# A change to a kernel

A Trainium2 kernel in Tile for eight cores. Each change is traced through the code before it is run; then its result is given, and at the end why.

## The inputs

From the reference program:

~~~python
D_MODEL = 1024
BATCH = 1
SEQ = 2048
DEPTH = 1
CHUNK = 64
MIX_WIDTH = D_MODEL
RWKV_WIDTH = 512
RWKV_HEAD = 64
RWKV_HEADS = RWKV_WIDTH // RWKV_HEAD
DECAY_LORA = 64
AAA_LORA = 64
GATE_LORA = 128
SGU_WIDTH = MIX_WIDTH - RWKV_WIDTH
SGU_GROUPS = 8
SGU_BLOCK = 2 * CHUNK
RWKV_IN = 3 * RWKV_WIDTH + DECAY_LORA + AAA_LORA + GATE_LORA
IN_WIDTH = RWKV_IN + 2 * SGU_WIDTH
MEM_LEN = 256
XA_HEADS = 4
XA_HEAD_DIM = D_MODEL // XA_HEADS
D_FF = ((8 * D_MODEL // 3 + 255) // 256) * 256
RMS_EPS = 1e-6
LN_EPS = 1e-5
LNX_EPS = 64e-5
kernel_name = "hybrid_rwkv7_gmlp_memxattn_block"
~~~

The reference program's inputs, by name, type and shape, before any split over the cores:

~~~text
x: bfloat16 [1, 2048, 1024]
mem: bfloat16 [1, 256, 1024]
norm1_g: bfloat16 [1, 1024]
w_in: bfloat16 [1, 1024, 2816]
shift_mu: bfloat16 [1, 1792]
w0: bfloat16 [1, 512]
w_lora_up: bfloat16 [1, 64, 512]
a0: bfloat16 [1, 512]
a_lora_up: bfloat16 [1, 64, 512]
g_lora_up: bfloat16 [1, 128, 512]
k_k: bfloat16 [1, 512]
k_a: bfloat16 [1, 512]
r_k: bfloat16 [1, 8, 64]
lnx_w: bfloat16 [1, 512]
lnx_b: bfloat16 [1, 512]
sgu_ln_w: bfloat16 [1, 512]
sgu_ln_b: bfloat16 [1, 512]
w_spatial: bfloat16 [1, 8, 128, 128]
b_spatial: bfloat16 [1, 8, 128]
w_out: bfloat16 [1, 1024, 1024]
norm2_g: bfloat16 [1, 1024]
mem_norm_g: bfloat16 [1, 1024]
wq_x: bfloat16 [1, 1024, 1024]
wk_x: bfloat16 [1, 1024, 1024]
wv_x: bfloat16 [1, 1024, 1024]
wo_x: bfloat16 [1, 1024, 1024]
norm3_g: bfloat16 [1, 1024]
w_gate: bfloat16 [1, 1024, 2816]
w_up: bfloat16 [1, 1024, 2816]
w_down: bfloat16 [1, 2816, 1024]
norm_f_g: bfloat16 [1024]
~~~

## The kernel

This version passes the check below. Parts that the changes do not touch are left out, as marked.

~~~python
import ml_dtypes
import numpy as np
from concourse import bass, mybir
from concourse.replica_groups import get_cc_xor_peer_info
AF = mybir.ActivationFunctionType
ALU = mybir.AluOpType
BF, HF, F32 = mybir.dt.bfloat16, mybir.dt.float16, mybir.dt.float32
AX = mybir.AxisListType
GROUPS = [list(range(8))]
ES = 0.6065306597126334
PX = dict(g1=(8, 8))
PA = dict(mu=(0, 14), a0=(14, 4), k_k=(18, 4), k_a=(22, 4))
PB = dict(r_k=(0, 4), lnx_w=(4, 4), lnx_b=(8, 4), g2=(12, 8))
def input_shard_spec():
    quad = ("core_a", "core_b")
    return {
        "mem": (None, "hbm", None),
        "wq_x": (None, None, quad),
        "wk_x": (None, None, quad),
        "wv_x": (None, None, quad),
        "wo_x": (None, quad, None),
    }
# ... lines 23 to 42 left out
def kernel(tc, ins, outs):
# ... lines 44 to 50 left out
    def enter(c):
        ctx.append(c)
        return c.__enter__()
    ps_pool = enter(tc.psum_pool(name="ps", bufs=6))
    cp = enter(tc.sbuf_pool(name="cp", bufs=1))
    def psum(shape=(128, 512), dt=F32):
        return ps_pool.tile(list(shape), dt, name="ps", tag="ps")
    LOW = 1500
    def quick(f, *a, **k):
        with tc.high_priority(offset=LOW + 900):
            return f(*a, **k)
    def psf(shape=(128, 512), dt=F32):
        return ps_pool.tile(list(shape), dt, name="pf", tag="pf", bufs=2)
    def P(shape, dt, name, pool=None, **k):
        return (pool or cp).tile(list(shape), dt, name=name, **k)
    wp = enter(tc.sbuf_pool(name="wp", bufs=2))
    rw = enter(tc.sbuf_pool(name="rw", bufs=1))
    sp = enter(tc.sbuf_pool(name="sp", bufs=1))
    def R(shape, dt, name, **k):
        return rw.tile(list(shape), dt, name=name, **k)
    onesr = R([1, 128], BF, "onesr")
    nc.gpsimd.memset(onesr[:], 1.0)
    E1 = R([128, 4, 4, 66], BF, "E1")
    nc.gpsimd.memset(E1[:, :, :, 0:1], 1.0)
    ones = P([128, 128], F32, "ones")
    nc.vector.memset(ones[:], 1.0)
# ... lines 77 to 91 left out
    def load_par(tile_, tab, nm, src, eng):
        o, n = tab[nm]
        eng.dma_start(out=tile_[o:o + n, :], in_=src.rearrange("(c p) -> c p", p=128))
    load_par(parX, PX, "g1", ins["norm1_g"][0], nc.gpsimd)
    for nm, src in (("mu", "shift_mu"), ("a0", "a0"), ("k_k", "k_k"), ("k_a", "k_a")):
        load_par(parA, PA, nm, ins[src][0], nc.gpsimd)
    wkv = P([128, 8, 1024], BF, "wkv", tag="A")
    wrg = P([128, 8, 768], BF, "wrg", tag="B")
# ... lines 100 to 114 left out
    MASKA = cst[:, 448:576]
    LM = [cst[:, 576 + 64 * i:640 + 64 * i] for i in range(6)]
    LMT0 = cst[:, 960:1024]
    IND = cst[:, 1024:1026]
    UBD = cst[:, 1026:1154]
    nhalf = P([128, 16], F32, "nhalf")
    nc.vector.memset(nhalf[:], -0.5)
    idh = P([128, 128], HF, "idh")
    def nosync(later, first):
        tc.add_manual_dep(later.ins, first.ins.name, mybir.DependencyInfo(mybir.DependencyClass.NoSync, mybir.DependencyReason.DATA))
    def rms_rstd(src, n, name, pool, eps=1e-6, after=None):
        junk = pool.tile([128, 1024], BF, name="junk", tag="junk")
        ss = pool.tile([128, 1], F32, name="ss", tag="ss")
        sq = nc.scalar.activation(junk[0:n, :], src, AF.Square, accum_out=ss[0:n, :])
        if after is not None:
            nosync(sq, after)
        ms = pool.tile([128, 1], F32, name="ms", tag="ms")
        nc.vector.tensor_scalar(ms[0:n, :], ss[0:n, :], 1.0 / 1024, eps, ALU.mult, ALU.add)
        rs = pool.tile([128, 1], F32, name=name)
        nc.gpsimd.tensor_tensor(rs[0:n, :], ms[0:n, :], nhalf[0:n, 0:1], op=ALU.pow)
        return rs
    xnT = P([128, 8, 258], HF, "xnT")
    x2 = P([128, 2, 1024], F32, "x2")
    zz = ones[:].bitcast(BF)
    order = {}
    def seq(eng, ins_):
        if eng in order:
            nosync(ins_, order[eng])
        order[eng] = ins_
        return ins_
    wz = psf()
    def warm(n):
        for _ in range(n):
            seq("P", mm(wz[:].rearrange("p (a b) -> p a b", a=2), lhsT=zz[:, 0:128], rhs=zz.unsqueeze(1).to_broadcast([128, 2, 256]), start=True, stop=True))
    warm(17)
    def norm_xn(src, rs, g, pre=None):
        xn = wp.tile([128, 1024], HF, name="xn", tag="xn")
        for e in range(2):
            sl = slice(e * 512, e * 512 + 512)
            if g is None:
                if e:
                    nc.scalar.activation(xn[:, sl], src[:, sl], AF.Identity, scale=rs[:])
                else:
                    nc.vector.tensor_scalar(xn[:, sl], src[:, sl], rs[:], None, ALU.mult)
            elif pre is not None and not e:
                nc.scalar.activation(xn[:, sl], pre[:], AF.Identity, scale=rs[:])
            else:
                nc.vector.scalar_tensor_tensor(xn[:, sl], src[:, sl], rs[:], g[:, sl], ALU.mult, ALU.mult)
        return xn
    def norm_T(src, n, rs, g, dst_fn, name, ps_fn=psum, behind=None, pre=None):
        return rows_T(norm_xn(src, rs, g, pre), dst_fn, ps_fn, behind)
    def rows_T(xn, dst_fn, ps_fn=psum, behind=None):
        tp = [ps_fn((128, 4, 128), HF) for _ in range(2)]
        for k in range(8):
            t = tr(tp[k // 4][:, k % 4, :], xn[:, k * 128:(k + 1) * 128], idh[:])
            if behind is not None:
                nosync(t, behind)
        dst_fn(tp)
# ... lines 173 to 175 left out
    for i in range(2):
        xns.append(wp.tile([128, 1024], HF, name="xn", tag="xn"))
        mss.append(wp.tile([128, 1], F32, name="ms", tag="ms"))
        rs1.append(wp.tile([128, 1], F32, name=f"rs1_{i}"))
    def sq_x(i):
        junk = wp.tile([128, 1024], BF, name="junk", tag="junk")
        ss = wp.tile([128, 1], F32, name="ss", tag="ss")
        seq("A", nc.scalar.activation(junk[:], xt[:, i, :], AF.Square, scale=1.0 / 32, accum_out=ss[:]))
        return ss
    def rs_x(i, ss):
        seq("V", nc.vector.tensor_scalar(mss[i][:], ss[:], 1e-6, None, ALU.add))
        seq("G", nc.gpsimd.tensor_tensor(rs1[i][:], mss[i][:], nhalf[:, 0:1], op=ALU.pow))
    def xg_(i, sl):
        seq("V", nc.vector.tensor_tensor(xg[i][:, sl], xt[:, i, sl], gbc[:, sl], op=ALU.mult))
# ... lines 190 to 210 left out
    seq("A", nc.scalar.activation(xns[0][:, hi], xg[0][:, hi], AF.Identity, scale=rs1[0][:]))
    seq("G", nc.gpsimd.tensor_tensor(rsp[:], xms[:], nhalf[:, 0:1], op=ALU.pow))
    tp0 = [psum((128, 4, 128), HF) for _ in range(2)]
    warm(4)
# ... lines 215 to 234 left out
    def prms(nm):
        tab, t = (PA, pvA) if nm in PA else (PB, pvB)
        o, n = tab[nm]
        return t[:, o:o + n]
    def prm(nm, i):
        return prms(nm)[:, i:i + 1]
# ... lines 241 to 260 left out
    def wcol(c, k):
        if 4 <= c < 12:
            return wkv[:, k, (c - 4) * 128:(c - 3) * 128]
        c = c if c < 4 else c - 8
        return wrg[:, k, c * 128:(c + 1) * 128]
    def zchunk(c, dst, filler=False):
        ps = psf() if filler else psum()
        for k in range(8):
            mm(ps[:, 0:257], lhsT=wcol(c, k), rhs=xnT[:, k, 0:257], start=(k == 0), stop=(k == 7))
        tmp = wp.tile([128, 256], F32, name="ztmp", tag="w1f" if filler else "w1")
        go = quick if c < 4 or c == 13 else (lambda f, *a, **k: f(*a, **k))
        go(nc.scalar.activation, tmp[:], ps[:, 1:257], AF.Identity, scale=omu[:, c:c + 1])
        go(nc.vector.scalar_tensor_tensor, dst, ps[:, 0:256], prm("mu", c), tmp[:], ALU.mult, ALU.add)
# ... lines 274 to 280 left out
    DT = R([128, 4, 4], F32, "DT")
# ... lines 282 to 287 left out
    AR = R([128, 4, 2, 4, 64], BF, "AR")
    al = R([128, 4, 4, 64], BF, "al", tag="al")
    be = R([128, 4, 4, 64], BF, "be")
# ... lines 291 to 294 left out
    AB = R([128, 2, 2, 2, 2, 64], BF, "AB")
    RB = R([128, 2, 2, 2, 2, 64], BF, "RB")
    AK = R([128, 2, 2, 2, 2, 64], BF, "AK", tag="cum")
    RK = R([128, 2, 2, 2, 2, 64], BF, "RK")
    M = [R([128, 8, 64], BF, f"M{g}") for g in range(2)]
    MT = [R([128, 8, 64], BF, f"MT{g}", tag=("T1", "T01")[g]) for g in range(2)]
    X = [R([128, 8, 64], BF, f"X{g}") for g in range(2)]
    XT = [R([128, 8, 64], BF, f"XT{g}") for g in range(2)]
# ... lines 303 to 305 left out
    def lmb(m, n=8):
        return m.unsqueeze(1).to_broadcast([128, n, 64])
# ... lines 308 to 316 left out
    def gate_a(g):
        for j in (2 * g, 2 * g + 1):
            psa = psum()
            mm(psa[:, 0:256], lhsT=lora[64:128, j * 128:(j + 1) * 128], rhs=h12[64:128, :], start=True, stop=True)
            nc.scalar.activation(tha[:, j, :], psa[:, 0:256], AF.Tanh, scale=0.5, bias=ha0[:, j:j + 1])
        nc.vector.tensor_scalar(tha[:, 2 * g:2 * g + 2, :], tha[:, 2 * g:2 * g + 2, :], 0.5, 0.5, ALU.mult, ALU.add)
    def decay(g):
        js = slice(2 * g, 2 * g + 2)
        pcu = psum()
        for j2 in range(2):
            for tau in range(2):
                mm(pcu[:, j2 * 256 + tau * 128:j2 * 256 + tau * 128 + 128],
                   lhsT=lwt[:, tau, (2 * g + j2) * 128:(2 * g + j2 + 1) * 128], rhs=UBD, start=True, stop=True)
        pcv = pcu[:].rearrange("p (j c t) -> p j c t", j=2, c=4)
        nc.scalar.activation(E1[:, js, :, 1:65], pcv, AF.Exp, scale=-0.5 * ES)
        nc.scalar.activation(E3[:, js], pcv, AF.Exp, scale=0.5 * ES)
        nc.vector.tensor_copy(DT[:, js], E1[:, js, :, 64])
    def k_norm(g):
        for j in (2 * g, 2 * g + 1):
# ... lines 336 to 338 left out
            else:
                nc.gpsimd.tensor_tensor(ksq[:, j, :], kap[:, j, :], kap[:, j, :], op=ALU.mult)
        pn = psum()
        for tau in range(2):
# ... lines 343 to 398 left out
    def half(t, lev, odd):
        return t.rearrange("p u (n two b) -> p u n two b", two=2, b=2 ** lev)[:, :, :, odd, :]
# ... lines 401 to 426 left out
    for g in range(2):
        js = slice(2 * g, 2 * g + 2)
        for j in (2 * g, 2 * g + 1):
            nc.gpsimd.tensor_scalar(k2[:, j, :], tha[:, j, :], hka[:, j:j + 1], oka[:, j:j + 1], ALU.mult, ALU.add)
        nc.gpsimd.tensor_tensor(k2[:, js, :], k2[:, js, :], kT[:, js, :], op=ALU.mult)
        nc.gpsimd.tensor_tensor(kt[:, js], v4(k2)[:, js], E3[:, js], op=ALU.mult)
    for g in range(2):
        js = slice(2 * g, 2 * g + 2)
        db = DT[:, js, :].unsqueeze(3).to_broadcast([128, 2, 4, 64])
        nc.gpsimd.tensor_tensor(beh[:, js], be[:, js], db, op=ALU.mult)
        nc.gpsimd.tensor_tensor(kth[:, js], kt[:, js], db, op=ALU.mult)
    RHS = R([128, 2, 2, 2, 2, 128], BF, "RHS", tag="RHS")
    bht = R([128, 2, 4, 128], BF, "bht")
# ... lines 440 to 490 left out
    brk = sp.tile([128, 4, 128], BF, name="brk")
    nc.gpsimd.tensor_tensor(brk[:], BONES.unsqueeze(1).to_broadcast([128, 4, 128]), prms("r_k").unsqueeze(2).to_broadcast([128, 4, 128]), op=ALU.mult)
    with tc.high_priority(offset=-LOW):
        tw = psf((128, 8, 128), BF)
        for g in range(8):
            nc.tensor.transpose(tw[:, g, :], wsr[:, g, :], I128)
        quick(nc.scalar.copy, wsT[:], tw[:])
        nc.gpsimd.affine_select(out=wsT[:], in_=wsT[:], pattern=[[0, 8], [1, 128]], compare_op=ALU.is_ge, fill=0.0, base=0, channel_multiplier=-1)
    with tc.high_priority(offset=-LOW):
        for j in range(4):
# ... lines 501 to 506 left out
    for d_, nm in ((wk, "wk_x"), (wv, "wv_x"), (wq, "wq_x"), (wo, "wo_x")):
        nc.sync.dma_start(out=d_, in_=ins[nm][0].rearrange("(k p) n -> p k n", p=128))
    rsm = rms_rstd(memt[:], 128, "rsm", wp, after=mem_after)
    xnm = norm_xn(memt[:], rsm, mgb)
    bsp = sp.tile([8, 2, 128], BF, name="bsp")
    for i in range(2):
        nc.sync.dma_start(out=bsp[:, i, :], in_=ins["b_spatial"][0])
    lwb = sp.tile([128, 2, 512], BF, name="lwb")
    nc.sync.dma_start(out=lwb[:, 0, :], in_=ins["sgu_ln_w"][0:1, :].to_broadcast([128, 512]))
    nc.sync.dma_start(out=lwb[:, 1, :], in_=ins["sgu_ln_b"][0:1, :].to_broadcast([128, 512]))
    sel = sp.tile([8, 4, 128], BF, name="sel")
    nc.gpsimd.memset(sel[:], 1.0)
    nc.gpsimd.affine_select(out=sel[:].rearrange("g j (a b) -> g j a b", a=2), in_=sel[:].rearrange("g j (a b) -> g j a b", a=2),
                            pattern=[[-2, 4], [-1, 2], [0, 64]], compare_op=ALU.is_equal, fill=0.0, base=0, channel_multiplier=1)
    Z = R([128, 2, 2, 2, 2, 128], BF, "Z")
# ... lines 522 to 532 left out
    for c in range(4):
        nc.gpsimd.tensor_tensor(Dg[:, c], I2.unsqueeze(1).to_broadcast([128, 4, 64]), DT[:, :, c:c + 1].to_broadcast([128, 4, 64]), op=ALU.mult)
    PT = R([128, 4, 4, 64], BF, "PT", tag="kth")
    T1 = R([128, 4, 128], BF, "T1", tag="T1")
# ... lines 537 to 541 left out
    Q = R([128, 3, 4, 64], F32, "Q")
# ... lines 543 to 596 left out
    Sall = R([128, 8, 4, 64], BF, "Sall", tag="Sall")
    nc.gpsimd.memset(Sall[:, 0], 0.0)
    wout = P([128, 8, 1024], BF, "wout", tag="B")
    nc.scalar.copy(wout[:, 0, 0:1], send[:, 0, 0:1])
# ... lines 601 to 610 left out
    def mm(*a, **k):
        i_ = nc.tensor.matmul(*a, **k)
        if tail[0] is not None:
            nosync(i_, tail[0])
        tail[0] = i_
        return i_
    def tr(*a):
        i_ = nc.tensor.transpose(*a)
        if tail[0] is not None:
            nosync(i_, tail[0])
        tail[0] = i_
        return i_
    def gates():
# ... lines 624 to 634 left out
        for j in range(4):
            pb = psum()
            mm(pb[:, 0:256], lhsT=brk[:, j, :], rhs=k2[:, j, :], start=True, stop=True)
            bo = wp.tile([128, 256], F32, name="bo", tag="w1f")
# ... lines 639 to 648 left out
        def proj(w_, d_):
            pk = psum()
            for d in range(2):
                for k in range(8):
                    mm(pk[:, d * 128:(d + 1) * 128], lhsT=w_[:, k, d * 128:(d + 1) * 128], rhs=mT[:, k, :], start=(k == 0), stop=(k == 7))
                if d:
                    nc.scalar.copy(d_[:], pk[:, 0:256].rearrange("p (a b) -> p a b", a=2))
                yield
# ... lines 657 to 679 left out
    def sgu_ln(tau):
        bst = sp.tile([128, 6], F32, name=f"bst{tau}")
        nosync(nc.vector.bn_stats(bst[:], gvv[:, tau, :]), dve[0])
        mv = sp.tile([128, 2], F32, name=f"mv{tau}")
        nc.vector.bn_aggr(mv[:], bst[:])
        ve = sp.tile([128, 1], F32, name=f"ve{tau}")
        nc.vector.tensor_scalar(ve[:], mv[:, 1:2], 1e-5, None, ALU.add)
        rl = sp.tile([128, 1], F32, name=f"rl{tau}")
        nc.gpsimd.tensor_tensor(rl[:], ve[:], nhalf[:, 0:1], op=ALU.pow)
        vc = sp.tile([128, 512], HF, name=f"vc{tau}")
        nc.vector.tensor_scalar(vc[:], gvv[:, tau, :], mv[:, 0:1], rl[:], ALU.subtract, ALU.mult)
# ... lines 691 to 706 left out
    def v_work():
        for tau in range(2):
            pv2 = psf()
            for k in range(8):
                mm(pv2[:], lhsT=xnT[:, k, 1 + tau * 128:129 + tau * 128], rhs=wins[:, k, 512:1024], start=(k == 0), stop=(k == 7))
                if k < 7:
                    yield
            nc.scalar.activation(gvv[:, tau, :], pv2[:], AF.Gelu_apprx_tanh)
            yield
    def sgu_work():
        for jj in range(2):
            pu = psf()
            for j2 in range(2):
                j = jj * 2 + j2
                for k in range(8):
                    mm(pu[:, j2 * 256:(j2 + 1) * 256], lhsT=wins[:, k, j * 128:128 + j * 128], rhs=xnT[:, k, 1:257], start=(k == 0), stop=(k == 7))
                    if k % 4 == 3 and (j2, k) != (1, 7):
                        yield
            nc.scalar.activation(uT[:, 2 * jj:2 * jj + 2, :], pu[:].rearrange("p (a b) -> p a b", a=2), AF.Gelu_apprx_tanh)
            yield
    def mix_work():
        for j in range(4):
            pmx = psf()
            mm(pmx[:, 0:256], lhsT=sel[:, j, :], rhs=bsp[:].rearrange("g a b -> g (a b)"), start=True, stop=False, skip_group_check=True)
            for tau in range(2):
                for a in range(2):
                    g = 2 * j + a
                    mm(pmx[q64(a), tau * 128:(tau + 1) * 128], lhsT=vn[:, tau, g * 64:(g + 1) * 64], rhs=wsT[:, g, :],
                       start=False, stop=True, skip_group_check=True)
            nc.vector.tensor_tensor(ym[:, 4 + j, :], pmx[:, 0:256], uT[:, j, :], op=ALU.mult)
            yield
# ... lines 738 to 761 left out
    def go(seq):
        for ch in seq:
            if ch.isupper():
                for _ in work[ch.lower()]:
                    pass
            else:
                next(work[ch], None)
    nc.gpsimd.tensor_tensor(k2[:], rT[:], k2[:], op=ALU.mult)
    gT = R([128, 4, 256], HF, "gT", tag="mgb")
    gw = R([128, 4, 256], BF, "gw", tag="ksq")
    gb = R([128, 4, 256], BF, "gb")
    mT = R([128, 8, 128], HF, "mT", tag="E3")
    KT = R([128, 2, 128], HF, "KT")
    VT = R([128, 2, 128], HF, "VT")
# ... lines 776 to 783 left out
    seen = sp.tile([128, 2, 8], F32, name="seen")
# ... lines 785 to 809 left out
    def y_chunks(tau):
        for p in range(2):
            c = tau * 2 + p
            for j in range(4):
                o = (tau * 4 + j) * 64
                for hp in range(2):
                    mm(pY[p][q64(hp), o:o + 64], lhsT=Sc[c][q64(hp), j, :], rhs=R2[q64(hp), j, c, :], start=False, stop=True, skip_group_check=True)
            pyv = pY[p][:, tau * 256:(tau + 1) * 256].rearrange("p (j t) -> p j t", j=4)
            nc.scalar.activation(y2[:, :, tau, p, :], pyv, AF.Square)
            nc.vector.tensor_tensor(yg[:, :, tau, p, :], pyv, gw5[:, tau, p], op=ALU.mult)
    def y_var(tau):
        pvr = psum()
        for j in range(4):
            mm(pvr[:, 2 * j:2 * j + 2], lhsT=y2[:, j, tau].rearrange("p a b -> p (a b)"), rhs=IND, start=True, stop=True)
        vr = wp.tile([128, 8], F32, name="vr", tag="vr")
        nc.vector.tensor_scalar(vr[:], pvr[:, 0:8], 1.0 / 64, 64e-5, ALU.mult, ALU.add)
        vh = wp.tile([128, 8], HF, name="vh", tag="vhl")
        nc.gpsimd.tensor_tensor(vh[:], vr[:], nhalf[:, 0:8], op=ALU.pow)
        vhs.append(vh)
    def y_norm(tau):
        pbr = psum()
        for j in range(4):
            for hp in range(2):
                mm(pbr[q64(hp), j * 128:(j + 1) * 128], lhsT=vhs[tau][:, 2 * j + hp:2 * j + hp + 1].to_broadcast([128, 64]), rhs=idh[:], start=True, stop=True)
        ygv = yg[:, :, tau].rearrange("p j a b -> p j (a b)")
        nc.vector.tensor_tensor(ygv, ygv, pbr[:].rearrange("p (j t) -> p j t", j=4), op=ALU.mult)
        nc.vector.tensor_tensor(ym[:, 0:4, tau * 128:(tau + 1) * 128], ygv, gb[:, :, tau * 128:(tau + 1) * 128], op=ALU.add)
    def w_o(i, kks):
        for e in range(2):
            for kk in kks:
                mm(po[i][e][:], lhsT=ym[:, kk, i * 128:(i + 1) * 128], rhs=wout[:, kk, e * 512:(e + 1) * 512], start=(kk == 0), stop=(kk == 7))
    def rms_halves(i, name):
        junk = wp.tile([128, 1024], BF, name="junk", tag="junk")
        ss = wp.tile([128, 2], F32, name="ss2", tag="ss2")
        for e in range(2):
            nc.scalar.activation(junk[:, e * 512:e * 512 + 512], x2[:, i, e * 512:e * 512 + 512], AF.Square, scale=1.0 / 32, accum_out=ss[:, e:e + 1])
        ms = wp.tile([128, 1], F32, name="ms2", tag="ms2")
        nc.vector.tensor_scalar(ms[:], ss[:, 0:1], ss[:, 1:2], 1e-6, ALU.add, ALU.add)
        rs = wp.tile([128, 1], F32, name=name)
        rs_pow[0] = nc.gpsimd.tensor_tensor(rs[:], ms[:], nhalf[:, 0:1], op=ALU.pow)
        return rs
    rs_pow = [None]
    hT = [P([128, 8, 128], HF, f"hT{i}", tag=f"h{i}") for i in range(2)]
    def put_h(i):
        def f(tp):
            nc.vector.tensor_copy(hT[i][:, 0:4, :], tp[0][:])
            nc.scalar.copy(hT[i][:, 4:8, :], tp[1][:])
        return f
    rs2 = [None, None]
    def res1(i):
        for e in range(2):
            nc.vector.tensor_tensor(x2[:, i, e * 512:(e + 1) * 512], po[i][e][:], xt[:, i, e * 512:(e + 1) * 512], op=ALU.add)
        rs2[i] = rms_halves(i, f"rs2_{i}")
    y_chunks(0)
    go("Vu")
    y_var(0)
    y_chunks(1)
    go("uk")
    y_var(1)
    go("gg")
    y_norm(0)
    go("kuku")
    y_norm(1)
    sgu_ln(0)
    sgu_ln(1)
    go("Ukk")
    po = [[psum(), psum()], [psum(), psum()]]
    w_o(0, range(4))
    go("kkM")
    w_o(0, range(4, 8))
    res1(0)
    w_o(1, range(8))
    res1(1)
    go("kk")
    norm_T(x2[:, 0, :], 128, rs2[0], None, put_h(0), "h2")
    go("K")
    vpow = rs_pow[0]
    def gather(buf, src, st, behind):
        with tc.collective(replica_groups=GROUPS, shared_outs=[buf[:]], sems=1, stream=st) as cc:
            inc = cc.remote_dma_broadcast_einops(buf[:], src, remote_sem=cc.sems[0], repeat="R p f -> S p R f")
            nosync(cc.triggers[-1], behind)
            cc.wait_inc(cc.sems[0], inc, acquire=[buf[:]])
        return cc.triggers[-1]
    ev = P([128, 8, 1024], HF, "ev", tag="big16")
    g_trig = gather(ev, gv[:, 0:1024], "gG", st_trig)
    tc.hold_ready_signals(GROUPS, vpow.ins, stream="gV")
    evv = P([128, 8, 1024], HF, "evv", tag="A")
    gather(evv, gv[:, 1024:2048], "gV", g_trig)
    for c_ in ctx[-2:][::-1]:
        c_.__exit__(None, None, None)
    del ctx[-2:]
    fp = enter(tc.sbuf_pool(name="fp", bufs=1, reuse_waits="tile"))
    g3b = P([128, 1024], BF, "g3b", fp)
    gfb = P([128, 1024], BF, "gfb", fp)
    NF = 22
    wgv = ins["w_gate"][0].rearrange("(k p) n -> p k n", p=128)
    wuv = ins["w_up"][0].rearrange("(k p) n -> p k n", p=128)
    wg, wu = [], []
    def load_gu(i):
        if i:
            wg.append(fp.tile([128, 8, 256], BF, name=f"wg{i}", tag="wg", bufs=5))
        wu.append(fp.tile([128, 8, 256], BF, name=f"wu{i}", tag="wu", bufs=5))
        nc.sync.dma_start(out=wg[i][:], in_=wgv[:, :, i * 256:(i + 1) * 256])
        nc.sync.dma_start(out=wu[i][:], in_=wuv[:, :, i * 256:(i + 1) * 256])
    wdn = P([128, 22, 1024], BF, "wdn", fp)
    wdv = ins["w_down"][0].rearrange("(k p) n -> p k n", p=128)
    def load_down(a, b):
        nc.sync.dma_start(out=wdn[:, a:b, :], in_=wdv[:, a:b, :])
    def prefetch():
        wg0 = fp.tile([128, 8, 256], BF, name="wg0", tag="wg", bufs=5)
        with tc.high_priority(offset=LOW):
            gate = nc.vector.tensor_copy(wg0[:, 0, 0:1], x2[:, 1, 0:1])
        wg.append(wg0)
        for i in range(5):
            if i == 0:
                nc.sync.dma_start(out=g3b[:], in_=ins["norm3_g"][0:1, :].to_broadcast([128, 1024]))
            load_gu(i)
            if i == 1:
                nc.sync.dma_start(out=gfb[:], in_=ins["norm_f_g"][:].unsqueeze(0).to_broadcast([128, 1024]))
        load_down(0, 4)
        return gate
    pre = prefetch()
    pT = [P([128, 8, 128], HF, f"pT{i}", tag=f"h{i}") for i in range(2)]
    pes, sms, tps = [], [], []
    xg3 = [fp.tile([128, 512], F32, name=f"xg3_{i}", tag=f"xg{i}") for i in range(2)]
    rs3 = [None, None]
    pss = [[None, None], [None, None]]
    for i in range(2):
        pes.append(wp.tile([128, 4, 256], HF, name="pe", tag="w2a"))
        sms.append(wp.tile([128, 12], F32, name="sm", tag="sm"))
        tps.append(None)
    hT3 = P([128, 8, 256], HF, "hT3", fp)
    def put_h3(i):
        def f(tp):
            nc.vector.tensor_copy(hT3[:, 0:4, i * 128:(i + 1) * 128], tp[0][:])
            nc.scalar.copy(hT3[:, 4:8, i * 128:(i + 1) * 128], tp[1][:])
        return f
    def scores(i, hh):
        pss[i][hh] = psum()
        for k in range(8):
            mm(pss[i][hh][:].rearrange("p (r m) -> p r m", r=4), lhsT=hT[i][:, k, :],
               rhs=ev[:, hh * 4:hh * 4 + 4, k * 128:(k + 1) * 128], start=(k == 0), stop=(k == 7))
    def softmax(i, hh):
        pe, sm = pes[i], sms[i]
        mx = nc.vector.tensor_reduce(sm[:, 2 * hh:2 * hh + 2], pss[i][hh][:].rearrange("p (h m) -> p h m", h=2), AX.X, ALU.max, negate=True)
        if i and hh:
            nosync(mx, pre)
        for h2_ in range(2):
            h = 2 * hh + h2_
            nc.scalar.activation(pe[:, h, :], pss[i][hh][:, h2_ * 256:(h2_ + 1) * 256], AF.Exp, bias=sm[:, h:h + 1], accum_out=sm[:, 4 + h:5 + h])
        nc.vector.reciprocal(sm[:, 8 + 2 * hh:10 + 2 * hh], sm[:, 4 + 2 * hh:6 + 2 * hh])
        for h in (2 * hh, 2 * hh + 1):
            nc.vector.tensor_scalar(pe[:, h, :], pe[:, h, :], sm[:, 8 + h:9 + h], None, ALU.mult)
    def probs_T(i, hh):
        if not hh:
            tps[i] = psf((128, 8, 128), HF)
        for m in range(4 * hh, 4 * hh + 4):
            tr(tps[i][:, m, :], pes[i][:, m // 2, (m % 2) * 128:(m % 2) * 128 + 128], idh[:])
        (nc.scalar.copy if hh else nc.vector.tensor_copy)(pT[i][:, 4 * hh:4 * hh + 4, :], tps[i][:, 4 * hh:4 * hh + 4, :])
    def values(i, e, mid=None):
        pvo = psum()
        for m in range(8):
            if m == 4 and mid:
                mid()
            mm(pvo[:], lhsT=pT[i][:, m, :], rhs=evv[:, m, e * 512:e * 512 + 512], start=(m == 0), stop=(m == 7))
        add = nc.vector.tensor_tensor(x2[:, i, e * 512:(e + 1) * 512], pvo[:], x2[:, i, e * 512:(e + 1) * 512], op=ALU.add)
        if i and not e:
            nosync(add, xn3_last[0])
        if not e:
            nc.vector.tensor_tensor(xg3[i][:], x2[:, i, 0:512], g3b[:, 0:512], op=ALU.mult)
        if e:
            rs3[i] = rms_halves(i, f"rs3_{i}")
    xn3_last = [None]
    def norm3(i):
        xn = wp.tile([128, 1024], HF, name="xn", tag="xn")
        nc.scalar.activation(xn[:, 0:512], xg3[i][:], AF.Identity, scale=rs3[i][:])
        xn3_last[0] = nc.vector.scalar_tensor_tensor(xn[:, 512:1024], x2[:, i, 512:1024], rs3[i][:], g3b[:, 512:1024], ALU.mult, ALU.mult)
        return xn
    scores(0, 0)
    norm_T(x2[:, 1, :], 128, rs2[1], None, put_h(1), "h2")
    scores(0, 1)
    softmax(0, 0)
    softmax(0, 1)
    scores(1, 0)
    probs_T(0, 0)
    scores(1, 1)
    probs_T(0, 1)
    softmax(1, 0)
    softmax(1, 1)
    values(0, 0)
    probs_T(1, 0)
    values(0, 1)
    probs_T(1, 1)
    xn30 = norm3(0)
    values(1, 0)
    values(1, 1, lambda: rows_T(xn30, put_h3(0), psf))
    xn31 = norm3(1)
    act = P([128, NF, 256], BF, "act", fp)
    EARLY = 4
    pgus = {}
    def gate_up(f, pgu, c0, n):
        o = (f % 2) * 128
        for w_, b0 in ((wg, 0), (wu, 256)):
            for k in range(8):
                mm(pgu[:, b0 + c0:b0 + c0 + n], lhsT=w_[f // 2][:, k, o:o + 128], rhs=hT3[:, k, c0:c0 + n], start=(k == 0), stop=(k == 7))
    for f in range(EARLY):
        pgus[f] = psum()
        gate_up(f, pgus[f], 0, 128)
        if f == 2:
            rows_T(xn31, put_h3(1), psf)
    mm, tr = nc.tensor.matmul, nc.tensor.transpose
    for f in range(NF):
        if f < EARLY:
            pgu = pgus[f]
            gate_up(f, pgu, 128, 128)
        else:
            pgu = psum()
            gate_up(f, pgu, 0, 256)
        sg = wp.tile([128, 256], F32, name="sg", tag="w1")
        nc.scalar.activation(sg[:], pgu[:, 0:256], AF.Silu)
        nc.vector.tensor_tensor(act[:, f, :], pgu[:, 256:512], sg[:], op=ALU.mult)
        if f % 2 and f // 2 + 5 < 11:
            load_gu(f // 2 + 5)
            load_down(4 + 3 * (f // 2), 7 + 3 * (f // 2))
    evo = [P([128, 8, 1024], BF, f"evo{i}", tag=("A", "big16")[i]) for i in range(2)]
    ov = out[0].rearrange("(r i p) d -> p r i d", r=8, i=2)
    fin = [fp.tile([128, 1024], BF, name=f"fin{i}", tag=f"fin{i}") for i in range(2)]
    xgf = [fp.tile([128, 512], F32, name=f"xgf{h}", tag=f"xg{h}") for h in range(2)]
    parts = [[(slice(0, 1024), [range(1, 8)])], [(slice(0, 512), [range(1, 4), range(4, 8)]), (slice(512, 1024), [range(1, 4), range(4, 8)])]]
    def box(i, sl, a, b):
        n = sl.stop - sl.start
        v = evo[i][:].rearrange("p r d -> p (r d)")[:, 8 * sl.start:8 * sl.stop]
        return v.rearrange("p (r d) -> p r d", d=n)[:, a:b]
    with tc.collective(replica_groups=GROUPS, shared_outs=[evo[0][:], evo[1][:]], sems=5, stream="fin") as cc:
        sem = iter(cc.sems)
        for i in range(2):
            junk = wp.tile([128, 1024], BF, name="junk", tag="junk")
            ss = wp.tile([128, 3], F32, name="ss3")
            m0 = wp.tile([128, 1], F32, name="ms2", tag="ms2")
            cuts = (0, 512, 896, 1024)
            for e, (c0, c1) in enumerate(zip(cuts, cuts[1:])):
                pd = psum()
                n = c1 - c0
                for f in range(NF):
                    mm(pd[:, 0:n], lhsT=act[:, f, i * 128:(i + 1) * 128], rhs=wdn[:, f, c0:c1], start=(f == 0), stop=(f == NF - 1))
                nc.vector.tensor_tensor(x2[:, i, c0:c1], pd[:, 0:n], x2[:, i, c0:c1], op=ALU.add)
                nc.scalar.activation(junk[:, c0:c1], x2[:, i, c0:c1], AF.Square, scale=1.0 / 32, accum_out=ss[:, e:e + 1])
                for a, b in ((c0, min(c1, 512)), (max(c0, 512), c1)):
                    if a < b:
                        nc.vector.tensor_tensor(xgf[a // 512][:, a % 512:a % 512 + b - a], x2[:, i, a:b], gfb[:, a:b], op=ALU.mult)
                if e == 1:
                    nc.vector.tensor_scalar(m0[:], ss[:, 0:1], ss[:, 1:2], 1e-6, ALU.add, ALU.add)
            rs = wp.tile([128, 1], F32, name=f"rs4_{i}")
            ms = wp.tile([128, 1], F32, name="ms3")
            nc.vector.tensor_tensor(ms[:], ss[:, 2:3], m0[:], op=ALU.add)
            nc.gpsimd.tensor_tensor(rs[:], ms[:], nhalf[:, 0:1], op=ALU.pow)
            nc.scalar.activation(fin[i][:, 0:384], xgf[0][:, 0:384], AF.Identity, scale=rs[:])
            nc.vector.tensor_scalar(fin[i][:, 384:512], xgf[0][:, 384:512], rs[:], None, ALU.mult)
            nc.vector.tensor_scalar(fin[i][:, 512:1024], xgf[1][:], rs[:], None, ALU.mult)
            part_sems = [[next(sem) for _ in groups] for _, groups in parts[i]]
            for arm in tc.SwitchCoreId([mybir.EngineType.Pool, mybir.EngineType.SP]):
                r = arm.logical % 8
                peer = [get_cc_xor_peer_info(arm.logical, q, node_id_4=arm.node_id_4) for q in range(1, 8)]
                if r:
                    to = peer[r - 1]
                    for (sl, groups), sems_ in zip(parts[i], part_sems):
                        for grp, sm_ in zip(groups, sems_):
                            if r in grp:
                                cc.remote_dma(box(i, sl, r, r + 1)[:, 0], fin[i][:, sl], remote_sem=sm_, pid=to.peer_pid, routing_id=to.peer_routing_id, dma_engine_mask=to.peer_dma_mask)
                else:
                    nc.sync.dma_start(out=ov[:, 0, i, :], in_=fin[i][:])
                    cc.wait_entry_barrier(synchronizes=[])
                    for (sl, groups), sems_ in zip(parts[i], part_sems):
                        for grp, sm_ in zip(groups, sems_):
                            n = sum(bin(peer[q - 1].peer_dma_mask).count("1") for q in grp)
                            cc.wait_inc(sm_, n, acquire=[box(i, sl, grp[0], grp[-1] + 1)])
                            for q in grp:
                                nc.sync.dma_start(out=ov[:, q, i, sl], in_=box(i, sl, q, q + 1)[:, 0])
    for c_ in ctx[::-1]:
        c_.__exit__(None, None, None)
~~~

## The check

Each version is built for the chip and then run in the instruction-level simulator with its race detector on. The run must end, and the outputs must be finite and agree with the reference within bounds. A version can fail by a data race, a semaphore race, a deadlock, NaN or inf, wrong values, a read of memory that it has not written, or a refusal by the build. The simulator fills memory that was never written with NaN and refuses most reads of bytes that still belong to an earlier tile. Tile gives a tile its slot at its first write; tiles of one tag take their slots in the order in which the code first writes them, while other ready work may be reordered; a deadlock over slots is found when the kernel is built.

## Change 1, to the kernel above

~~~diff
--- before.py
+++ after.py
@@ -1046,7 +1046,7 @@
             junk = wp.tile([128, 1024], BF, name="junk", tag="junk")
             ss = wp.tile([128, 3], F32, name="ss3")
             m0 = wp.tile([128, 1], F32, name="ms2", tag="ms2")
-            cuts = (0, 512, 896, 1024)
+            cuts = (0, 512, 768, 1024)
             for e, (c0, c1) in enumerate(zip(cuts, cuts[1:])):
                 pd = psum()
                 n = c1 - c0
@@ -1060,9 +1060,7 @@
                 if e == 1:
                     nc.vector.tensor_scalar(m0[:], ss[:, 0:1], ss[:, 1:2], 1e-6, ALU.add, ALU.add)
             rs = wp.tile([128, 1], F32, name=f"rs4_{i}")
-            ms = wp.tile([128, 1], F32, name="ms3")
-            nc.vector.tensor_tensor(ms[:], ss[:, 2:3], m0[:], op=ALU.add)
-            nc.gpsimd.tensor_tensor(rs[:], ms[:], nhalf[:, 0:1], op=ALU.pow)
+            nc.gpsimd.scalar_tensor_tensor(rs[:], ss[:, 2:3], m0[:], nhalf[:, 0:1], ALU.add, ALU.pow)
             nc.scalar.activation(fin[i][:, 0:384], xgf[0][:, 0:384], AF.Identity, scale=rs[:])
             nc.vector.tensor_scalar(fin[i][:, 384:512], xgf[0][:, 384:512], rs[:], None, ALU.mult)
             nc.vector.tensor_scalar(fin[i][:, 512:1024], xgf[1][:], rs[:], None, ALU.mult)
~~~

### Trace

1. Hunk by hunk.
 - Hunk 1: `cuts` goes from `(0, 512, 896, 1024)` to `(0, 512, 768, 1024)`. It touches the widths of the second and third column pieces: `pd`, the `wdn` columns, `x2`, `junk`, `xgf`, `gfb` and the `ss` columns.
 - Hunk 2: the tile `ms` (name "ms3") and its Vector add are removed. The Pool `tensor_tensor` with `ALU.pow` becomes a Pool `scalar_tensor_tensor` on `ss[:, 2:3]`, `m0[:]` and `nhalf[:, 0:1]`, writing `rs`.

2. Pieces by hand, for i = 0.
 - e = 0: c0 = 0, c1 = 512, n = 512. The pairs are (0, 512) and (512, 512), and the second is skipped.
 - e = 1: c0 = 512, c1 = 768, n = 256. The pairs are (512, 512), skipped, and (512, 768), which writes `xgf[1][:, 0:256]`.
 - e = 2: c0 = 768, c1 = 1024, n = 256. The pairs are (768, 512), skipped, and (768, 1024), which writes `xgf[1][:, 256:512]`.
 Is any column missed? 512 + 256 + 256 = 1024, and `xgf[1]` is written over 0:512. Trip i = 1 is identical.

3. Do the matmuls still fit their banks? `pd` is a 128 x 512 fp32 tile, 2 KiB per partition. Each group writes `pd[:, 0:n]` with n of 512, 256 or 256, over f = 0 to 21, with `start` only at f = 0 and `stop` at 21. The PSUM skill page limits one output to one 2 KiB bank, which all three keep. Each `pd` is its own tile in tag "ps", and still three are taken per i, so the slot sequence is unchanged.

4. Who writes the bytes that the new instruction reads? `accum_out=ss[:, e:e + 1]` writes columns 0, 1 and 2, each once. `m0` is written at e == 1 by `nc.vector.tensor_scalar(m0[:], ss[:, 0:1], ss[:, 1:2], 1e-6, ALU.add, ALU.add)`, after both its columns. `nhalf` is filled at the start by `nc.vector.memset(nhalf[:], -0.5)`. All three inputs are therefore written earlier, under these names.

5. Is the value the same? The old form was ms = ss2 + m0 and rs = ms ^ -0.5. The new form takes in0 = `ss[:, 2:3]`, scalar = `m0[:]`, in1 = `nhalf[:, 0:1]`: (ss2 + m0) ^ -0.5. This operand order matches the Vector use `scalar_tensor_tensor(xn[:, sl], src[:, sl], rs[:], g[:, sl], ALU.mult, ALU.mult)`, where the third argument is the [128, 1] scalar. m0 carries ss0 + ss1 + 1e-6, and the 1/32 scale squared gives the 1/1024 mean. The partition of 1024 columns between the sums moves only rounding. The base of the power is positive, so no NaN arises.

6. Which waits go with the removed Vector add? It waited on ScalarE for `ss[:, 2:3]` and handed `ms` to Pool. The Pool instruction now reads `ss` (ScalarE), `m0` (Vector) and `nhalf` (Vector), and writes `rs`. Tile derives these dependencies from the tile accesses, and no manual edge names the removed instruction: `rs_pow`, `order` and `dve` are not set here. `rs` is still read by ScalarE and Vector through `scale=rs[:]` and `rs[:]`.

7. Slots. `m0` uses tag "ms2" in `wp` with two slots, shared with `rms_halves`. Its last reader moves from Vector to Pool, and the release follows all accessors. First writes stay in the order m0 (i = 0), m0 (i = 1), since each is written at its own e == 1. Could i = 1 wait in a circle? With two slots, it reuses one from an `rms_halves` call that ended long before. The removal of "ms3" only frees bytes.

8. Is the new instruction legal on Pool? The operands are all SBUF tiles, fp32, [128, 1], starting at partition 0, so the rule that GpSimd cannot touch PSUM is kept. `ALU.pow` already runs on Pool in `nc.gpsimd.tensor_tensor(rs[:], ms[:], nhalf[:, 0:1], op=ALU.pow)`, and Pool already takes a pointer scalar in `nc.gpsimd.tensor_scalar(k2[:, j, :], tha[:, j, :], hka[:, j:j + 1], ...)`. Whether `scalar_tensor_tensor` itself is accepted on Pool is not shown by any printed line; the Trainium skill does not say. This stays open as a possible refusal. The neighbours on Pool are the remote sends that follow in `SwitchCoreId`, which read `fin`, not `ss`.

9. The sends: `box`, `parts` and the five semaphores work on `fin` slices 0:1024, 0:512 and 512:1024, none of which depends on `cuts`. `fin` is still written at 0:384, 384:512 and 512:1024, after `rs`.

10. Weighing. Columns, banks, values, waits and slots all close. The riskiest new access is the Pool read of `m0` as a pointer scalar with `ss[:, 2:3]`; the writer at e == 1 and the third `accum_out` close it, with Tile's tracking ordering them. The remaining doubt is a build refusal of that instruction on Pool, which nothing printed supports. The forecast is a pass.

Verdict before the run: it passes the check (chance of passing: 64 in 100).

### Result

The version was refused by the build.

~~~text
ValueError: I-3196: Engine Pool is invalid for TensorScalarPtr instruction. Must be DVE. A scalar_tensor_tensor runs only on the Vector engine (DVE), and the compiler refuses the program. Use nc.vector.scalar_tensor_tensor
~~~

## Trying a fix

Step 8 left this refusal open. I-3196 names Pool and TensorScalarPtr, the form built from the new `nc.gpsimd.scalar_tensor_tensor`. Two Pool `tensor_tensor` calls through `rs` still drop `ms` and the Vector add, and keep `ALU.pow` on the engine and in the form printed elsewhere.

~~~diff
--- before.py
+++ after.py
@@ -1061,5 +1061,6 @@
                     nc.vector.tensor_scalar(m0[:], ss[:, 0:1], ss[:, 1:2], 1e-6, ALU.add, ALU.add)
             rs = wp.tile([128, 1], F32, name=f"rs4_{i}")
-            nc.gpsimd.scalar_tensor_tensor(rs[:], ss[:, 2:3], m0[:], nhalf[:, 0:1], ALU.add, ALU.pow)
+            nc.gpsimd.tensor_tensor(rs[:], ss[:, 2:3], m0[:], op=ALU.add)
+            nc.gpsimd.tensor_tensor(rs[:], rs[:], nhalf[:, 0:1], op=ALU.pow)
             nc.scalar.activation(fin[i][:, 0:384], xgf[0][:, 0:384], AF.Identity, scale=rs[:])
             nc.vector.tensor_scalar(fin[i][:, 384:512], xgf[0][:, 384:512], rs[:], None, ALU.mult)
~~~

No Pool `scalar_tensor_tensor` remains, and the value is still (ss2 + m0) ^ -0.5. The new risk is the in-place power on `rs`: input and output are the same [128, 1] column, as in the printed in-place product on `k2`, and Tile orders it after the add. No tile is added, and the cuts still cover 1024 columns. A second refusal hidden by the first is possible but unlikely. Chance of passing: 94 in 100.

The patched version passed the check.

The pass confirms that the refusal is gone and that the changed `cuts` stand together with the two Pool calls; the version was not run on a chip. The patch cures the fault and keeps the removal of `ms` and of the Vector add. It gives up the single fused instruction, and adds a second Pool instruction that waits on the first through `rs`.

## Why change 1 failed

The rule comes from the build's message: a `scalar_tensor_tensor` runs only on the Vector engine. It concerns the engine and the instruction; the message objects to no shape, dtype or memory. Before the change these lines kept it, since the add was a Vector `tensor_tensor` and the power a Pool `tensor_tensor`.

On a chip. The build refuses this version, so no program exists and nothing reaches a chip.

The trace in hindsight. Step 8 reached the right question, "Whether `scalar_tensor_tensor` itself is accepted on Pool is not shown by any printed line", and left it open; step 10 then set it aside as a refusal "which nothing printed supports" and forecast a pass. Support was taken from other instructions, a Pool `tensor_tensor` with `ALU.pow` and a Pool `tensor_scalar` with a pointer scalar. Neither shows that the fused form is legal on that engine.

The printed code held a hint, not a proof: every printed `scalar_tensor_tensor` call before the change goes to Vector, while Pool is given `tensor_tensor`, `tensor_scalar`, `memset` and `affine_select`.

The deciding counts of steps 2, 3 and 9 hold on recounting: 512 + 256 + 256 = 1024, three `pd` tiles per trip, five semaphores.

To carry over. When a change gives an engine a fused instruction that no printed line runs there, check that instruction's own engine rule; the legality of its parts on that engine settles nothing. A `scalar_tensor_tensor` belongs on Vector, by the message.
